# A change to a kernel

A Trainium2 kernel in raw Bass. Each change is traced through the code before it is run; then its result is given, and at the end why.

## The inputs

From the reference program:

~~~python
D_MODEL = 1024
BATCH = 1
SEQ = 256
DEPTH = 1
HEAD_DIM = 64
SWA_Q_HEADS = 8
SWA_KV_HEADS = 2
SWA_GROUP = SWA_Q_HEADS // SWA_KV_HEADS
WINDOW = 128
FOX_HEADS = 4
MLA_HEADS = 4
MLA_Q_RANK = 256
MLA_KV_RANK = 128
MLA_NOPE_DIM = 64
MLA_ROPE_DIM = 32
MLA_V_DIM = 64
ROPE_THETA = 10000.0
REL_BUCKETS = 32
REL_MAX_DIST = 128
D_FF = 2816
CONV_WIDTH = 3
Q_BLOCK = 128
EPS = 1e-6
NEG_INF = -1e30
SWA_WIDTH = SWA_Q_HEADS * HEAD_DIM
FOX_WIDTH = FOX_HEADS * HEAD_DIM
MLA_WIDTH = MLA_HEADS * MLA_V_DIM
MIX_WIDTH = SWA_WIDTH + FOX_WIDTH + MLA_WIDTH
SWA_COLS = (SWA_Q_HEADS + 2 * SWA_KV_HEADS) * HEAD_DIM
FOX_COLS = 3 * FOX_HEADS * HEAD_DIM + FOX_HEADS
MLA_COLS = MLA_Q_RANK + MLA_KV_RANK + MLA_ROPE_DIM
IN_COLS = SWA_COLS + FOX_COLS + MLA_COLS
MLA_QK_DIM = MLA_NOPE_DIM + MLA_ROPE_DIM
DEPTH_2 = 2
N_SB_HEADS = 8
N_MOBA_HEADS = 8
N_ATT_HEADS = N_SB_HEADS + N_MOBA_HEADS
ATT_W = N_ATT_HEADS * HEAD_DIM
SB_QBLOCK = 128
MOBA_BLOCK = 256
MOBA_TOPK = 3
NEG = -1e30
def setup_inputs(seed=0):
    out = dict(first_inputs(seed))
    for name, value in second_inputs(seed + 1).items():
        if name != "x":
            out[name + "_2"] = value
    return out
def setup_inputs(seed=0):
    import zlib
    import numpy as np
    out = dict(_drawn_inputs(seed))
    spreads = {}
    factors = {'swa_sinks': 3.27, 'conv_b': 2.961, 'ret_gn_2': 4.108}
    for name, (base, spread) in spreads.items():
        noise = np.random.default_rng([zlib.crc32(name.encode()), seed]).standard_normal(out[name].shape)
        drawn = base * np.exp(spread * noise) if base else spread * noise
        out[name] = __import__('jax').numpy.asarray(drawn.astype(out[name].dtype))
    for name, factor in factors.items():
        out[name] = (out[name] * factor).astype(out[name].dtype)
    return out
~~~

## The kernel

This version passes the check below. Parts that the changes do not touch are left out, as marked.

~~~python
import math
from contextlib import ExitStack
import concourse.bass as bass
import numpy as np
from concourse import mybir
F32 = mybir.dt.float32
F32R = mybir.dt.float32r
ACT = mybir.ActivationFunctionType
ALU = mybir.AluOpType
P = 128
S = 256
D = 1024
DT = D // P
# ... lines 14 to 16 left out
EPS = 1e-6
# ... lines 18 to 21 left out
BUCKETS, MAX_DIST, WINDOW = 32, 128, 128
BAND = 384
RET_H, RET_DV = 4, 512
THETA = 10000.0
RAW_SLOTS, SPLIT_SLOTS = 4, 2
CHUNK = 2048
# ... lines 28 to 34 left out
LAT0, LAT1, KA, QA0, ROWS0, ROWS1, MLA, QA1, QF, KF = range(10)
# ... lines 36 to 43 left out
class Phase:
    def __init__(self, name, n, kt, nb, per_unit, chunk0, unit0):
        self.name, self.n, self.kt, self.nb, self.per_unit = name, n, kt, nb, per_unit
        self.chunk0, self.unit0 = chunk0, unit0
# ... lines 48 to 54 left out
    def halves(self, c):
        n = self.size(c)
        if self.name == "w_in" and c == MLA:
            at = 2 * 3 * P
        elif self.name == "w_in" and c in (ROWS0, ROWS1):
            at = n // 2
        else:
            at = n // 2 if n // P % 2 == 0 else (n // P + 1) // 2 * P
        if c == 1 and self.name in FOLLOWS_DOWN:
            at = (HALF + 1) // 2 * P
        return (0, at), (at, n)
def lay_out_phases():
    out, chunk, unit = {}, 0, 0
    for name, n, kt, nb, per in PHASES:
        ph = out[name] = Phase(name, n, kt, nb, per, chunk, unit)
        chunk, unit = chunk + n, unit + ph.units
    return out
PH = lay_out_phases()
# ... lines 73 to 75 left out
    for ph in ORDER:
# ... lines 77 to 86 left out
    for at, steps_, f in ADA_STEPS:
# ... lines 88 to 92 left out
COLS = {}
# ... lines 94 to 101 left out
ARENA = 17152
ADA0 = ARENA - 2 * CHUNK
EARLY = [("y", 2048), ("sq", 2048)]
# ... lines 105 to 107 left out
FFN = EARLY + [("u", 1024), ("g", 512), ("hid", 512)]
ATT2 = [("q", 2048), ("k", 2048), ("v", 2048)] + TAB2 + [("z", 384 * 8), ("s", 1152)]
RET = [("q", 2048), ("k", 2048), ("v", 4096)] + TAB3 + [("inner", 1536), ("t", 2048), ("sq", 1024), ("g", 2048), ("rb", S)]
# ... lines 111 to 113 left out
class Step:
    def __init__(self, j, i=None):
        self.j, self.i = j, i
    def n(self, f):
        if self.i is None:
            return f(self.j)
        by = f(self.j + UNROLL) - f(self.j)
        return self.i * by + f(self.j) if by else f(self.j)
# ... lines 122 to 132 stand in the diff
    return sum(NORM_GROUPS[norm])
def scaled_before(norm):
    return sum(norm_tiles(i) for i in range(norm))
def tiles_before(norm):
    return sum(norm_tiles(i) for i in SPLITS if i < norm)
def groups_before(norm):
    return sum(len(NORM_GROUPS[i]) for i in range(norm))
def gathered_before(norm):
    return sum(additions(i, n) for i in range(norm) for n in NORM_GROUPS[i])
DEFERRED = (FFNPRE, L0, L0F, L1, L1F)
DEFERRED_CHUNKS = 3
ROW_STAGE = {FFNPRE: 0, L0: 1}
ZW = S + 2
# ... lines 146 to 153 stand in the diff
def group_of(norm, k):
    at = 0
    for g, n in enumerate(NORM_GROUPS[norm]):
# ... lines 157 to 164 left out
MLA_OUT, SWA_OUT, FOX_OUT = range(3)
# ... lines 166 to 169 left out
def build(nc, dram):
    ctx = ExitStack()
    with ctx:
        def sb(name, n, dt=F32, parts=P):
            return ctx.enter_context(nc.sbuf_tensor(name, [parts, n], dt))
        def sem(name):
            return ctx.enter_context(nc.semaphore(name))
        raw = [sb(f"raw{i}", CHUNK) for i in range(RAW_SLOTS)]
        w_hi = [sb(f"w_hi{i}", CHUNK, F32R) for i in range(SPLIT_SLOTS)]
        w_lo = [sb(f"w_lo{i}", CHUNK, F32R) for i in range(SPLIT_SLOTS)]
        h_hi, h_lo = sb("h_hi", DT * ZW, F32R), sb("h_lo", DT * ZW, F32R)
# ... lines 181 to 183 left out
        ident, ones = sb("ident", P), sb("ones", S)
# ... lines 185 to 188 left out
        stat, warm, row_stat = sb("stat", 32), sb("warm", 16), sb("row_stat", 32)
# ... lines 190 to 202 left out
            return out
        e0, a1, ff, a2, rt = parts(EARLY), parts(ATT1), parts(FFN), parts(ATT2), parts(RET, ARENA)
        a2["e"] = arena[:, ADA0:ADA0 + 3072]
# ... lines 206 to 211 stand in the diff
        kn_at = sum(n for _, n in ATT1[:[name for name, _ in ATT1].index("kn")])
        kn_and_v = arena[:, kn_at + S:kn_at + 3 * S]
        a1["mixed"], a1["sq"] = (arena[:, ADA0 + 2 * D + i * RING * S:ADA0 + 2 * D + (i + 1) * RING * S] for i in range(2))
        def col(name, j, n=1, rows=P):
            o = COLS[name][0]
            return cols[0:rows, o + j:o + j + n]
        psum = [ctx.enter_context(nc.psum_tensor(f"psum{i}", [P, 512], F32)) for i in range(8)]
        lin, sco, tra, att = psum[0:2], psum[2:4], psum[4:6], psum[6:8]
        ssum = sco[0][:, 0:6]
        turned, side = tra, att[1]
        def sums_bank(i):
# ... lines 223 to 229 stand in the diff
        hi_ready, split_ready, half_done = sem("hi_ready"), sem("split_ready"), sem("half_done")
        row_done = sem("row_done")
        lin_free = [sem(f"lin_free{i}") for i in range(2)]
        mla_units, v_rows, gate_turned = sem("mla_units"), sem("v_rows"), sem("gate_turned")
        rows_done, row_sq, row_copied, row_ms, row_root, row_diag, row_turned, row_x = (sem(n) for n in (
            "rows_done", "row_sq", "row_copied", "row_ms", "row_root", "row_diag", "row_turned", "row_x"))
        settled_conv, settled_qk = sem("settled_conv"), sem("settled_qk")
        mix_sq, mix_sum, mix_ms, mix_root, mix_fac, mix_hh, mix_tiles = (sem(n) for n in (
            "mix_sq", "mix_sum", "mix_ms", "mix_root", "mix_fac", "mix_hh", "mix_tiles"))
        mix_part, mla_scaled, swa_left, row_y = (sem(n) for n in ("mix_part", "mla_scaled", "swa_left", "row_y"))
# ... lines 240 to 251 stand in the diff
        x_gains, pool_tiles, rbc_twin = sem("x_gains"), sem("pool_tiles"), sem("rbc_twin")
        dve_chain, act_chain = sem("dve_chain"), sem("act_chain")
        rot_ready, rot_done, f_in, f_ln, f_ready = (sem(n) for n in (
            "rot_ready", "rot_done", "f_in", "f_ln", "f_ready"))
        scores, scores_read, exps, probs, trans, trans_out, pv, att_out, o_hi, o_tiles = (sem(n) for n in (
            "scores", "scores_read", "exps", "probs", "trans", "trans_out", "pv", "att_out", "o_hi", "o_tiles"))
        z_ready, z_masked, z_neg, z_exp, z_ln, lm_ready, z_sum, z_sticks, stick = (sem(n) for n in (
            "z_ready", "z_masked", "z_neg", "z_exp", "z_ln", "lm_ready", "z_sum", "z_sticks", "stick"))
        conv_in, conv_tap, gelu_ready, hid_ready, hid_hh, hid_tiles = (sem(n) for n in (
# ... lines 261 to 279 left out
        def mod_col(layer, which, k):
            return mod[:, 48 * layer + 8 * which + k:48 * layer + 8 * which + k + 1]
# ... lines 282 to 288 stand in the diff
        }
        for i, layer, which in ((L0, 0, 0), (L0F, 0, 3), (L1, 1, 0), (L1F, 1, 3)):
            NORM[i] = (x[:, :], e0["sq"], e0["y"],
                       lambda k, i=i: gscale[:, 8 * (L0, L0F, L1, L1F).index(i) + k:8 * (L0, L0F, L1, L1F).index(i) + k + 1],
                       lambda k, layer=layer, which=which: mod_col(layer, which, k), hh, hl)
# ... lines 294 to 403 left out
        def out_ready(eng, c, first, r, n):
            if (r, n) == (1, 1):
                eng.wait_ge(half_done, 2 * (PH["w_out"].chunk0 + c + 1))
# ... lines 407 to 409 left out
        def turned_rows(k):
            return (tra + att)[k // 2][:, k % 2 * S:k % 2 * S + S]
        row_diag_of = lambda r: diag[:, (4 + r) * P:(5 + r) * P]
        def rotated(r):
            return a2["q" if r < 2 else "k"][:, (4 + r % 2 * 2) * S:(6 + r % 2 * 2) * S]
# ... lines 415 to 427 stand in the diff
                if f(step.j) >= 2:
                    sp.wait_ge(ada_out, step.n(lambda c: f(c) - 1))
                sp.dma_start(ada_raw[slot], dram["ada"][bass.ds(step.n(lambda c: f(c) * P), P), :]).then_inc(ada_in[slot], 16)
            def weights_of(ph):
                def load(step):
                    chunk = ph.chunk0 + step.j
                    slot, n = chunk % RAW_SLOTS, ph.size(step.j)
                    if chunk >= RAW_SLOTS:
                        sp.wait_ge(split_ready, step.n(lambda c: 2 * (ph.chunk0 + c - RAW_SLOTS + 1)))
                    src = dram[ph.name][bass.ds(step.n(lambda c: c * P), P), 0:n]
                    sp.dma_start(raw[slot][:, 0:n], src).then_inc(raw_in[slot], 16)
                return load
            def phase(ph):
                load = weights_of(ph)
                def one(step):
                    if ph.name != "w_in" or step.j:
# ... lines 444 to 449 stand in the diff
                        sp.wait_ge(h_tiles, tiles_before(FFNPRE))
                        sp.dma_start(arena[:, TAB2_AT:TAB2_AT + dram["tab2"].shape[1]], dram["tab2"]).then_inc(tab2_in, 16)
                    if ph.name == "gu1" and step.j == 9:
                        sp.wait_ge(h_tiles, tiles_before(FINAL))
                        sp.wait_ge(ada_out, ada_before("gu1", 0))
                        sp.dma_start(cond_silu, dram["cond"]).then_inc(cond_in, 16)
# ... lines 456 to 476 left out
        def _(pool):
            added = [0]
            def add_squares(i):
                sq, k0 = NORM[i][1], 0
# ... lines 481 to 489 left out
            def hidden(step):
# ... lines 491 to 497 left out
                nc.gpsimd.tensor_tensor(hid_lo[:, cut], hid, hid_hi[:, cut].bitcast(F32), ALU.subtract).then_inc(hid_tiles, 1)
            def remainder(base):
                def one(step):
# ... lines 501 to 503 left out
                    nc.gpsimd.tensor_tensor(hid_lo[:, cut], ff["hid"][:, S * (j % 2):S * (j % 2) + S], hid_hi[:, cut].bitcast(F32),
                                            ALU.subtract).then_inc(hid_tiles, 1)
# ... lines 506 to 521 stand in the diff
                pool.wait_ge(rbc_copied, deferred_before(i) + 1)
                ph = PH[AHEAD[i]]
                for c in range(DEFERRED_CHUNKS):
                    for b in range(2):
                        if b == 0:
                            pool.wait_ge(first_left, DEFERRED_CHUNKS * deferred_before(i) + c + 1)
                        else:
                            pool.wait_ge(lin_free[(ph.unit0 + c) % 2], (ph.unit0 + c) // 2 + 1)
# ... lines 530 to 536 stand in the diff
                if i in (L0F, L1F):
                    steps(pool, FT, 2, 0, remainder(FT if i == L0F else 2 * FT))
                if i == L1:
                    for h in range(RET_H):
                        pool.wait_ge(ret_sq, 2 * h + 2)
                        nc.gpsimd.tensor_tensor(rt["sq"][:, 0:512], rt["sq"][:, 0:512], rt["sq"][:, 512:1024], ALU.add)\
                            .then_inc(ret_added, 1)
                        pool.wait_ge(ret_added, 2 * h + 1)
                        nc.gpsimd.tensor_tensor(rt["sq"][:, 0:S], rt["sq"][:, 0:S], rt["sq"][:, S:2 * S], ALU.add).then_inc(ret_added, 1)
# ... lines 546 to 554 left out
        def _(act):
            chain = [0]
            def link(ins):
                chain[0] += 1
                ins.then_inc(act_chain, 1)
                act.wait_ge(act_chain, chain[0])
            def hi(chunk, step=None, ph=None, ahead=None):
                if chunk >= CHUNKS or chunk in SPLIT_AHEAD.values() and ahead is None:
                    return
                of, c = phase_of(chunk)
# ... lines 565 to 575 left out
            def square(i, k=0, n=1, src=None):
                to, at = NORM[i][1], slice(k * S, (k + n) * S)
                nc.scalar.activation(to[:, at], NORM[i][0][:, at] if src is None else src, ACT.Square).then_inc(sq_ready, n)
            def warm_root(i):
                nc.scalar.activation(warm[:, i:i + 1], ones[:, 0:1], ACT.Sqrt)
            def root(i):
                n = 2 * len(NORM_GROUPS[i])
                act.wait_ge(ms_ready, nth(i))
                nc.scalar.activation(stat[:, 6:6 + n], stat[:, 0:n], ACT.Sqrt).then_inc(root_ready, 1)
            def round_tile(i, k):
                _, _, tmp, _, shift, dst, _ = NORM[i]
                cut = slice(k * S, (k + 1) * S)
                act.wait_ge(t_ready, scaled_before(i) + k + 1)
                if shift(k) is None:
                    ins = nc.scalar.activation(dst[:, cut], tmp[:, cut], ACT.Copy)
                else:
                    ins = nc.scalar.activation(dst[:, cut], tmp[:, cut], ACT.Identity, bias=shift(k))
                ins.then_inc(hh_ready, 1)
            def round_h(i):
                for k in range(norm_tiles(i)):
                    round_tile(i, k)
# ... lines 597 to 623 stand in the diff
            def exp_pair(p):
                for h in range(2):
                    n = 2 * p + h
# ... lines 627 to 651 left out
            def scale_mla():
                act.wait_ge(mix_fac, 1)
                units_done(act, out_unit(OUT_SWA, 0, 0))
                for r in range(2):
                    nc.scalar.activation(mix_rows[:, r * D:(r + 1) * D], mix_rows[:, r * D:(r + 1) * D], ACT.Identity,
                                         scale=mix_factor(MLA_OUT, r)).then_inc(mla_scaled, 1)
# ... lines 658 to 1155 left out
        def _(pe):
# ... lines 1157 to 1160 left out
            def weights(chunk, step, ph):
                pe.wait_ge(split_ready, step.n(lambda c: 2 * (ph.chunk0 + c) + 1))
                s = chunk % SPLIT_SLOTS
                return w_hi[s], w_lo[s]
            def second_half(ph, step):
                pe.wait_ge(split_ready, step.n(lambda c: 2 * (ph.chunk0 + c) + 2))
            def by_feature(ph, step, first_tiles=None, rhs=None, k0=lambda c: 0, midway=None, free=True):
                j = step.j
                f = lambda c: (c + ph.per_unit) // ph.per_unit - 1
                whi, wlo = weights(ph.chunk0 + j, step, ph)
# ... lines 1171 to 1175 left out
                cut2 = ph.halves(j)[1][0] // P
# ... lines 1177 to 1179 left out
                half_at = 0
                for n, (b, k) in enumerate(order):
# ... lines 1182 to 1184 left out
                    if at >= cut2 and half_at == 0:
                        half_at = 1
# ... lines 1187 to 1197 left out
            def by_wide_row(ph, c, midway=None, rhs=(h_hi, h_lo), k0=0, hooks={}):
                weights_of = weights(ph.chunk0 + c, Step(c), ph)
                whi, wlo = weights_of
                first, c0 = c % 2 == 0, c - c % 2
                for r in range(2):
# ... lines 1203 to 1207 left out
                    for k in range(4):
# ... lines 1209 to 1214 left out
                        nc.tensor.matmul(bank[:, :], rhs[0][:, t:t + P], whi[:, w], start=first and k == 0, stop=False,
                                         skip_group_check=True)
                        nc.tensor.matmul(bank[:, :], rhs[0][:, t:t + P], wlo[:, w], start=False, stop=False, skip_group_check=True)
                        ins = nc.tensor.matmul(bank[:, :], rhs[1][:, t:t + P], whi[:, w], start=False, stop=not first and k == 3,
                                               skip_group_check=True)
# ... lines 1220 to 1223 left out
            def keep_busy(n, bank=tra[1]):
                for _ in range(n):
                    nc.tensor.matmul(bank[:, 0:S], busy[:, 0:P], busy[:, :], start=True, stop=True)
            def sums(i, wait=0, bank=tra[1], first=True, last=True):
                sq, k0, added = NORM[i][1], 0, gathered_before(i)
                keep_busy(wait, bank)
                for g, n in enumerate(NORM_GROUPS[i]):
# ... lines 1231 to 1245 stand in the diff
                                                   skip_group_check=True)
                    k0 += n
                if last:
                    ins.then_inc(ssum_ready, 1)
            def spread(i):
                for g in range(len(NORM_GROUPS[i])):
                    for r in range(2):
                        pe.wait_ge(diag_ready, 2 * (groups_before(i) + g) + r + 1)
                        at = slice((2 * g + r) * P, (2 * g + r + 1) * P)
                        ins = nc.tensor.matmul(spread_bank(i, g)[:, r * P:(r + 1) * P], ones[:, 0:P], diag[:, at], start=True, stop=True)
                ins.then_inc(rbc_ready, 1)
            def norm(i, wait=8, chain=14, bank=tra[1]):
                sums(i, wait, bank, first=False)
                keep_busy(chain, bank)
                spread(i)
                for r in range(2):
                    ins = nc.tensor.matmul(tra[0][:, r * P:(r + 1) * P], ones[:, 0:P], diag[:, r * P:(r + 1) * P], start=True, stop=True)
                ins.then_inc(rbc_twin, 1)
# ... lines 1264 to 1287 stand in the diff
                    order.sort(key=lambda o: o[1])
# ... lines 1289 to 1309 stand in the diff
                    bank = lin[r]
                    if c == ROWS0:
                        bank_free(UNIT_OF[c] + r)
                    for k in range(4):
# ... lines 1314 to 1320 left out
                        ins = nc.tensor.matmul(out, h_lo[:, t:t + P], whi[:, w], start=False, stop=c == ROWS1 and k == 3,
                                               skip_group_check=True)
# ... lines 1323 to 1361 left out
            def sum_pair(p):
# ... lines 1363 to 1365 left out
                for r in range(2):
                    g, at = 2 * mix_group(PAIR_TILE[p]) + r, p % RING * S + r * P
                    ins = nc.tensor.matmul(side[:, g:g + 1], a1["sq"][:, at:at + P], ones[:, 0:1],
# ... lines 1369 to 1375 stand in the diff
                pe.wait_ge(tab1_in, 16)
                units_done(pe, 2)
                rotate(tra[0], a1["perm"], a1["kr"]).then_inc(rot_ready, 1)
            features(ph, KA, bank_free(2), 1, DT, hooks={4: rotate_keys})
            sums(LATENT)
# ... lines 1381 to 1389 left out
            whi, wlo = weights(MLA, Step(MLA), ph)
# ... lines 1391 to 1671 left out
            HOOKS = {
# ... lines 1673 to 1750 left out
                    ins = nc.tensor.matmul(ssum[:, r:r + 1], rt["sq"][:, r * P:r * P + P], ones[:, 0:1],
                                           start=r == 0, stop=r == 1, skip_group_check=True)
# ... lines 1753 to 1780 left out
        def _(dve):
            chain = [0]
            def link(ins):
                chain[0] += 1
                ins.then_inc(dve_chain, 1)
                dve.wait_ge(dve_chain, chain[0])
            tt, stt, ts = nc.vector.tensor_tensor, nc.vector.scalar_tensor_tensor, nc.vector.tensor_scalar
            def lo(chunk, step=None, ph=None, ahead=None):
                if chunk >= CHUNKS or chunk in SPLIT_AHEAD.values() and ahead is None:
                    return
                of, c = phase_of(chunk)
                at = (lambda f: f(chunk)) if step is None else (lambda f: step.n(lambda c: f(ph.chunk0 + c + 1)))
                s = chunk % SPLIT_SLOTS
                for half, (a, b) in enumerate(of.halves(c)):
                    if ahead in (0, 1) and half != ahead:
                        continue
                    dve.wait_ge(hi_ready, at(lambda k: 2 * k + half + 1))
                    tt(w_lo[s][:, a:b], raw[chunk % RAW_SLOTS][:, a:b], w_hi[s][:, a:b].bitcast(F32), ALU.subtract)\
                        .then_inc(split_ready, 1)
            def rstd(i):
                sizes = NORM_GROUPS[i]
                n = 2 * len(sizes)
                dve.wait_ge(ssum_ready, nth(i))
                for g, nt in enumerate(sizes):
# ... lines 1805 to 1811 stand in the diff
                for c in range(n):
                    ts(diag[:, c * P:(c + 1) * P], ident[:, :], stat[:, 24 + c:25 + c], -0.5, ALU.mult, ALU.mult).then_inc(diag_ready, 1)
# ... lines 1814 to 1824 left out
            def scale_tiles(i, then):
                dve.wait_ge(rbc_ready, nth(i))
                n = norm_tiles(i)
                for k in range(n + 1):
                    if k < n:
                        scale_tile(i, k).then_inc(t_ready, 1)
                    if k:
                        then(k - 1)
            def tiles_of(i):
                _, _, tmp, _, shift, hi_, lo_ = NORM[i]
                def rest_of(k):
                    cut = slice(k * S, (k + 1) * S)
                    dve.wait_ge(hh_ready, tiles_before(i) + k + 1)
                    if shift(k) is None:
# ... lines 1839 to 1851 stand in the diff
                    meanwhile()
                tiles_of(i)
# ... lines 1854 to 1861 left out
            def row_residual(ph, i, gain_):
                stage = ROW_STAGE[i]
                dve.wait_ge(row_sq, 4 * (stage + 1))
                stt(row_stat[:, 0:2], row_stat[:, 28:30], EPS, row_stat[:, 30:32], ALU.add, ALU.add).then_inc(row_ms, 1)
                refine(row_root, stage + 1, row_stat, 2)
                for r in range(2):
                    ts(row_diag_of(r), ident[:, :], row_stat[:, 24 + r:25 + r], -0.5, ALU.mult, ALU.mult).then_inc(row_diag, 1)
                def rest_of(k):
# ... lines 1870 to 1875 stand in the diff
                    cut = slice(k * S, (k + 1) * S)
                    stt(x[:, cut], turned_rows(k), gain_(k), x[:, cut], ALU.mult, ALU.add).then_inc(row_x, 1)
                    if k:
                        rest_of(k - 1)
                rest_of(DT - 1)
            def piece(step, f):
                slot = f(step.j) % 2
                sums, o = ada_sums[:, 2 * slot:2 * slot + 2], COLS["ada_b"][0]
# ... lines 1884 to 1889 left out
                tt(mod[:, bass.ds(step.n(lambda c: 2 * f(c)), 2)], sums, cols[:, bass.ds(step.n(lambda c: o + 2 * f(c)), 2)],
                   ALU.add).then_inc(ada_out, 1)
            def pieces(name, step):
# ... lines 1893 to 1915 stand in the diff
                link(tt(v3(tile, nt), v3(tile, nt), over(cos, nt), ALU.mult))
                tmp = ROT_TMP[n]
                link(tt(v3(tmp, nt), v3(rot, nt), over(sin, nt), ALU.mult))
                tt(tile, tile, tmp, ALU.add).then_inc(rot_done, 1)
# ... lines 1920 to 2073 left out
                def rest_of(k):
                    cut = slice(k * S, (k + 1) * S)
                    dve.wait_ge(hh_ready, tiles_before(i) + k + 1)
                    if shift(k) is None:
                        ins = tt(lo_[:, cut], tmp[:, cut], hi_[:, cut].bitcast(F32), ALU.subtract)
                    else:
                        ins = stt(lo_[:, cut], tmp[:, cut], shift(k), hi_[:, cut].bitcast(F32), ALU.add, ALU.subtract)
                    ins.then_inc(h_tiles, 1)
# ... lines 2082 to 2445 left out
def tables():
# ... lines 2447 to 2451 left out
    earlier = (key < query).astype(f32)
# ... lines 2453 to 2475 left out
    onehot = np.zeros((BUCKETS + 1, BAND), f32)
    onehot[:BUCKETS] = (np.arange(BUCKETS)[:, None] == bucket[None, :]) & inside[None, :]
    onehot[BUCKETS] = np.where(inside, 0.0, NEG)
# ... lines 2479 to 2495 left out
def lay_out(i):
# ... lines 2497 to 2512 left out
        return np.concatenate([chunk(c) for c in range(w.shape[1] // 256)], 0)
    def pad(a, n):
        return np.concatenate([a, np.zeros(a.shape[:-1] + (n - a.shape[-1],), f32)], -1)
    def columns(v):
# ... lines 2517 to 2522 stand in the diff
    w = i["w_in"][0]
    a, f, m = w[:, :768], w[:, 768:1540], w[:, 1540:]
    w_in = [chunks(m[:, :256], 256), blocks(np.concatenate([m[:, 256:384], np.tile(m[:, 384:416], (1, 4))], 1)),
# ... lines 2526 to 2542 left out
    def halves(w):
        a = w.reshape(2, HALF, P, DT, P).transpose(3, 0, 2, 1, 4)
        return np.ascontiguousarray(a).reshape(2 * DT * P, HALF * P)
    arrays["up"] = blocks(paired(i["w_up"][0]))
    arrays["down"] = row_chunks(i["w_down"][0])
    at = [D * part + D // 2 * kind for kind in range(2) for part in range(2)]
# ... lines 2549 to 2564 left out
    rel = np.concatenate([i["rel_bias"][:, heads], np.ones((1, 8), f32)], 0)
# ... lines 2566 to 2577 left out
def program(nc, arrays):
    dram = {n: nc.dram_tensor(f"in_{n}", a.shape, F32, kind="ExternalInput").ap() for n, a in arrays.items()}
    dram["out"] = nc.dram_tensor("out_0", (P, DT * S), F32, kind="ExternalOutput").ap()
    band = nc.dram_tensor("band", (8, BAND), F32, kind="Internal")
    rows = nc.dram_tensor("band_rows", (P, 8 * BAND), F32, kind="Internal")
# ... lines 2583 to 2586 left out
def kernel(**inputs):
    import concourse.bacc as bacc
    from concourse.bass_utils import run_bass_kernel_spmd
    arrays = lay_out({n: np.asarray(a) for n, a in inputs.items()})
# ... lines 2591 to 2594 left out
~~~

## The check

Each version is built for the chip and then run in the instruction-level simulator with its race detector on. The run must end, and the outputs must be finite and agree with the reference within bounds. A version can fail by a data race, a semaphore race, a deadlock, NaN or inf, wrong values, a read of memory that it has not written, or a refusal by the build. The simulator fills memory that was never written with NaN and refuses most reads of bytes that still belong to an earlier tile.

## Change 1, to the kernel above

~~~diff
--- before.py
+++ after.py
@@ -122,11 +122,11 @@
 def steps(eng, n, lead, tail, body):
     for c in range(n):
         body(Step(c))
-NORM_GROUPS = [[8], [2, 1], [], [], [], [8], [], [8], [8], [8], [8], [8]]
+NORM_GROUPS = [[], [2, 1], [], [], [], [8], [], [8], [8], [8], [8], [8]]
 PRE, LATENT, GROUP, GROUP_F, POST, FFNPRE, FFNPOST, L0, L0F, L1, L1F, FINAL = range(12)
 AHEAD = {FFNPRE: "up", L0: "qkv", L0F: "gu0", L1: "ret_in", L1F: "gu1"}
 SPLIT_AHEAD = {norm: PH[name].chunk0 + 1 for norm, name in AHEAD.items()}
-SPLITS = [PRE, LATENT, FFNPRE, L0, L0F, L1, L1F]
+SPLITS = [LATENT, FFNPRE, L0, L0F, L1, L1F]
 def nth(norm):
     return sum(bool(NORM_GROUPS[i]) for i in range(norm + 1))
 def norm_tiles(norm):
@@ -146,8 +146,6 @@
 def deferred_before(norm):
     return sum(i < norm for i in DEFERRED)
 def additions(norm, n):
-    if norm == PRE:
-        return 0
     if norm in DEFERRED:
         return 5 if norm == L0F else 6
     return max(n - 1 - 3, 0)
@@ -206,6 +204,11 @@
         s2 = (a2["s"][:, 0:768], arena[:, ADA0 + 3072:ADA0 + 3840])
         a2["rot"] = diag[:, 0:2 * S]
         rt["rot"] = rt["t"][:, 0:2 * S]
+        x_rows, row_h = e0["sq"], e0["y"]
+        def row_part(of, r, n):
+            return of[:, r * D + n * 512:r * D + (n + 1) * 512]
+        def turned_x(k):
+            return (tra + att)[k // 2][:, k % 2 * S:k % 2 * S + S]
         band, onehot = arena[0:8, 4096:4096 + BAND], arena[0:BUCKETS + 1, 4096 + BAND:4096 + 2 * BAND]
         a1["gate"] = a1["lat"][:, 0:2 * S]
         mix_rows = arena[:, ADA0:ADA0 + 2 * D]
@@ -223,7 +226,7 @@
             return {LATENT: side, FFNPRE: att[0], L0: att[0]}.get(i, sco[0])[:, 0:6]
         def spread_bank(i, g):
             return {LATENT: side, FFNPRE: att[1], L0: att[1]}.get(i, sco[1])[:, g * S:(g + 1) * S]
-        x_in = [sem(f"x_in{i}") for i in range(2)]
+        x_in, x_rows_in = sem("x_in"), [sem(f"x_rows_in{i}") for i in range(2)]
         cols_in, tab1_in, tab2_in, tab3_in = (sem(n) for n in ("cols_in", "tab1_in", "tab2_in", "tab3_in"))
         onehot_in, ident_in, band_out, bias_in, y_out = sem("onehot_in"), sem("ident_in"), sem("band_out"), sem("bias_in"), sem("y_out")
         raw_in = [sem(f"raw_in{i}") for i in range(RAW_SLOTS)]
@@ -240,12 +243,14 @@
         ada_in = [sem(f"ada_in{i}") for i in range(2)]
         ada_sum, ada_out, cond_in, cond_ready = (sem(n) for n in ("ada_sum", "ada_out", "cond_in", "cond_ready"))
         ones_filled, band_ps, band_ready = sem("ones_filled"), sem("band_ps"), sem("band_ready")
-        sq_ready, ssum_ready, pre_added = sem("sq_ready"), sem("ssum_ready"), sem("pre_added")
+        sq_ready, ssum_ready = sem("sq_ready"), sem("ssum_ready")
+        pre_sq, pre_ms, pre_root, pre_factor, pre_turned, pre_hh, pre_tiles = (sem(n) for n in (
+            "pre_sq", "pre_ms", "pre_root", "pre_factor", "pre_turned", "pre_hh", "pre_tiles"))
+        pre_first_row, pre_rows = sem("pre_first_row"), sem("pre_rows")
         ms_ready, root_ready = sem("ms_ready"), sem("root_ready")
         diag_ready, rbc_ready, t_ready = sem("diag_ready"), sem("rbc_ready"), sem("t_ready")
         hh_ready, h_tiles, x_tiles = sem("hh_ready"), sem("h_tiles"), sem("x_tiles")
-        odd_tiles = sem("odd_tiles")
-        first_in, first_hi, first_lo = sem("first_in"), sem("first_hi"), sem("first_lo")
+        first_in, first_hi, first_lo = [sem(f"first_in{q}") for q in range(2)], sem("first_hi"), sem("first_lo")
         gain_ready, z_shift_hi, z_shift_lo, z_hh, z_tiles = (sem(n) for n in ("gain_ready", "z_shift_hi", "z_shift_lo", "z_hh", "z_tiles"))
         rbc_copied, first_left, settled, first_products = (sem(n) for n in ("rbc_copied", "first_left", "settled", "first_products"))
         sq_added, busy_ready = sem("sq_added"), sem("busy_ready")
@@ -282,7 +287,6 @@
         hh, hl = h_hi[:, 0:DT * S], h_lo[:, 0:DT * S]
         no_shift = lambda k: None
         NORM = {
-            PRE: (x[:, :], e0["sq"], e0["y"], lambda k: col("pre", k), no_shift, hh, hl),
             LATENT: (a1["lat"], a1["s"], a1["lat"], lambda k: col("qlat", k) if k < 2 else col("kvlat", 0), no_shift, hid_hi, hid_lo),
             FFNPRE: (x[:, :], e0["sq"], e0["y"], lambda k: col("ffnpre", k), no_shift, hh, hl),
             FINAL: (x[:, :], e0["sq"], e0["y"], lambda k: col("final", k), None, None, None),
@@ -415,13 +419,14 @@
         block = ctx.enter_context(nc.Block())
         @block.sync
         def _(sp):
-            for k in (0, DT // 2):
-                cut = slice(k * S, (k + DT // 2) * S)
-                sp.dma_start(x[:, cut], dram["x"][:, cut]).then_inc(x_in[2 * k // DT], 16)
+            for r in range(2):
+                cut = slice(r * D, (r + 1) * D)
+                sp.dma_start(x_rows[:, cut], dram["x_rows"][:, cut]).then_inc(x_rows_in[r], 16)
             sp.dma_start(ident[:, :], dram["ident"]).then_inc(ident_in, 16)
             sp.dma_start(cols[:, :], dram["cols"]).then_inc(cols_in, 16)
-            sp.dma_start(onehot, dram["onehot"]).then_inc(onehot_in, 16)
-            for (a, b), landed in ((PH["w_in"].halves(LAT0)[0], first_in), (PH["w_in"].halves(LAT0)[1], raw_in[0])):
+            for a, b, landed in ((0, 512, first_in[0]), (512, 1024, first_in[1]), (1024, 2048, raw_in[0])):
+                if a == 512:
+                    sp.dma_start(onehot, dram["onehot"]).then_inc(onehot_in, 16)
                 sp.dma_start(raw[0][:, a:b], dram["w_in"][0:P, a:b]).then_inc(landed, 16)
             def load_ada(step, f):
                 slot = f(step.j) % 2
@@ -444,6 +449,8 @@
                         load(step)
                     if ph.name == "w_in" and step.j == 1:
                         sp.dma_start(cond_silu, dram["cond"]).then_inc(cond_in, 16)
+                    if ph.name == "w_in" and step.j == 4:
+                        sp.dma_start(x[:, :], dram["x"]).then_inc(x_in, 16)
                     if ph.name == "w_in" and step.j == 2:
                         sp.dma_start(arena[:, TAB1_AT:TAB1_AT + dram["tab1"].shape[1]], dram["tab1"]).then_inc(tab1_in, 16)
                     if ph.name == "up" and step.i is None and step.j == 5:
@@ -506,16 +513,8 @@
                 return one
             pool.wait_ge(band_ready, 1)
             pool.dma_start(dram["band"], band).then_inc(band_out, 16)
-            def odd_rest(k):
-                cut = slice(k * S, (k + 1) * S)
-                pool.wait_ge(hh_ready, k + 1)
-                nc.gpsimd.tensor_tensor(h_lo[:, cut], e0["y"][:, cut], h_hi[:, cut].bitcast(F32), ALU.subtract).then_inc(odd_tiles, 1)
-            odd_rest(1)
-            odd_rest(3)
             pool.wait_ge(band_out, 16)
             pool.dma_start(dram["band_rows"], dram["band_repeat"]).then_inc(band_out, 16)
-            odd_rest(5)
-            odd_rest(7)
             pool.wait_ge(band_out, 32)
             pool.dma_start(v3(a1["bias"], 8), dram["band_skew"]).then_inc(bias_in, 16)
             def settle(i):
@@ -530,7 +529,7 @@
                         nc.gpsimd.tensor_tensor(settled_tile(i, c, b), settled_tile(i, c, b), rbc_copy(i), ALU.mult)\
                             .then_inc(settled, 1)
             for i in range(len(NORM_GROUPS)):
-                if i != PRE and NORM_GROUPS[i]:
+                if NORM_GROUPS[i]:
                     add_squares(i)
                 if i in DEFERRED:
                     settle(i)
@@ -597,27 +596,38 @@
             act.wait_ge(ones_filled, 1)
             warm_root(PRE)
             nc.scalar.activation(busy[:, :], ones[:, :], ACT.Copy).then_inc(busy_ready, 1)
-            for k in (0, 2):
-                act.wait_ge(x_in[0], 16)
-                square(PRE, k, 2)
-            act.wait_ge(x_in[1], 16)
-            nc.scalar.activation(e0["sq"][:, 4 * S:6 * S], x[:, 4 * S:6 * S], ACT.Square).then_inc(sq_ready, 4)
+            for r in range(2):
+                act.wait_ge(x_rows_in[r], 16)
+                nc.scalar.activation(row_part(row_h, r, 0), row_part(x_rows, r, 0), ACT.Square, scale=D ** -0.5,
+                                     accum_out=row_stat[:, 28 + r:29 + r]).then_inc(pre_sq, 1)
             def first_quarter(q):
-                return nc.scalar.activation(w_hi[0][:, q * 512:(q + 1) * 512], raw[0][:, q * 512:(q + 1) * 512], ACT.Copy)
-            act.wait_ge(first_in, 16)
-            first_quarter(0).then_inc(first_hi, 1)
-            root(PRE)
-            first_quarter(1).then_inc(hi_ready, 1)
+                nc.scalar.activation(w_hi[0][:, q * 512:(q + 1) * 512], raw[0][:, q * 512:(q + 1) * 512], ACT.Copy)\
+                    .then_inc(hi_ready if q % 2 else first_hi, 1)
+            def round_turned(k):
+                act.wait_ge(pre_turned, k + 1)
+                nc.scalar.activation(h_hi[:, k * S:(k + 1) * S], turned_x(k), ACT.Identity, scale=col("pre", k)).then_inc(pre_hh, 1)
+            act.wait_ge(pre_ms, 1)
+            nc.scalar.activation(row_stat[:, 6:8], row_stat[:, 0:2], ACT.Sqrt).then_inc(pre_root, 1)
+            act.wait_ge(pre_factor, 1)
+            nc.scalar.activation(row_part(row_h, 0, 0), row_part(x_rows, 0, 0), ACT.Identity, scale=row_stat[:, 24:25]).then_inc(pre_first_row, 1)
+            act.wait_ge(first_in[0], 16)
+            first_quarter(0)
+            act.wait_ge(cols_in, 16)
+            round_turned(0)
+            round_turned(1)
+            act.wait_ge(first_in[1], 16)
+            first_quarter(1)
+            round_turned(2)
+            round_turned(3)
+            act.wait_ge(raw_in[0], 16)
+            first_quarter(2)
             act.wait_ge(band_ps, 1)
-            nc.scalar.activation(band, tra[0][0:8, 0:BAND], ACT.Copy).then_inc(band_ready, 1)
-            round_tile(PRE, 0)
-            act.wait_ge(raw_in[0], 16)
-            first_quarter(2).then_inc(first_hi, 1)
-            round_tile(PRE, 1)
-            round_tile(PRE, 2)
-            first_quarter(3).then_inc(hi_ready, 1)
-            for k in range(3, DT):
-                round_tile(PRE, k)
+            nc.scalar.activation(band, sco[0][0:8, 0:BAND], ACT.Copy).then_inc(band_ready, 1)
+            round_turned(4)
+            round_turned(5)
+            first_quarter(3)
+            round_turned(6)
+            round_turned(7)
             hi(LAT1)
             act.wait_ge(cond_in, 16)
             nc.scalar.activation(cond_silu, cond_silu, ACT.Silu).then_inc(cond_ready, 1)
@@ -1231,15 +1241,11 @@
                     gathered = additions(i, n)
                     added += gathered
                     todo = [k0] + list(range(k0 + 1 + gathered, k0 + n))
-                    if i == PRE:
-                        todo = [4, 5, 0, 1]
                     for k in todo[:-1] * first + todo[-1:] * last:
                         pe.wait_ge(sq_ready, scaled_before(i) + k + 1)
-                        if i == PRE and k == 0:
-                            pe.wait_ge(pre_added, 1)
                         if gathered and k == k0:
                             pe.wait_ge(sq_added, added)
-                        opens = k == (todo[0] if i == PRE else 0)
+                        opens = k == 0
                         for r in range(2):
                             ins = nc.tensor.matmul(sums_bank(i)[:, 2 * g + r:2 * g + r + 1], sq[:, k * S + r * P:k * S + r * P + P], ones[:, 0:1],
                                                    start=opens and r == 0, stop=k0 + n == norm_tiles(i) and k == todo[-1] and r == 1,
@@ -1264,24 +1270,29 @@
             def rotate(bank, perm, src):
                 return nc.tensor.matmul(bank[:, 0:S], perm, src, start=True, stop=True)
             pe.wait_ge(busy_ready, 1)
-            keep_busy(20)
-            pe.wait_ge(ones_filled, 1)
-            sums(PRE)
+            keep_busy(20, sco[1])
+            pe.wait_ge(ident_in, 16)
+            def turn_x(k):
+                for r in range(2):
+                    if r == 0 and k < 4:
+                        pe.wait_ge(pre_first_row, 1)
+                    else:
+                        pe.wait_ge(pre_rows, 1 if k < 4 else 2 + r)
+                    ins = nc.tensor.transpose(turned_x(k)[:, r * P:(r + 1) * P], row_h[:, r * D + k * P:r * D + (k + 1) * P], ident[:, :])
+                ins.then_inc(pre_turned, 1)
+            turn_x(0)
+            turn_x(1)
             pe.wait_ge(cols_in, 16)
             pe.wait_ge(onehot_in, 16)
-            nc.tensor.matmul(tra[0][0:8, 0:BAND], col("rel", 0, 8, BUCKETS + 1), onehot, start=True, stop=True).then_inc(band_ps, 1)
-            keep_busy(6)
-            spread(PRE)
-            keep_busy(8)
+            nc.tensor.matmul(sco[0][0:8, 0:BAND], col("rel", 0, 8, BUCKETS + 1), onehot, start=True, stop=True).then_inc(band_ps, 1)
+            turn_x(2)
+            turn_x(3)
             def bank_free(unit):
                 if unit >= 2:
                     pe.wait_ge(lin_free[unit % 2], unit // 2)
                 return lin[unit % 2]
-            def features(ph, c, bank, nb, kt, rhs=(h_hi, h_lo), first_tiles=None, hooks={}, whole=True, odd=None):
-                if odd is None:
-                    whi, wlo = weights(ph.chunk0 + c, Step(c), ph)
-                else:
-                    whi, wlo = w_hi[0], w_lo[0]
+            def features(ph, c, bank, nb, kt, rhs=(h_hi, h_lo), first_tiles=None, hooks={}, whole=True):
+                whi, wlo = weights(ph.chunk0 + c, Step(c), ph)
                 cut2, blocks, half_at = ph.halves(c)[1][0] // P, nb * kt, 0
                 order = [(b, k) for b in range(nb) for k in range(kt)]
                 if first_tiles is not None:
@@ -1289,21 +1300,38 @@
                 for n, (b, k) in enumerate(order):
                     if n in hooks:
                         hooks[n]()
-                    at = b * kt + k if odd is None else n
-                    if odd is not None and n % 4 == 0:
-                        pe.wait_ge(split_ready if n % 8 else first_lo, n // 8 + 1)
-                    elif odd is None and at >= cut2 and half_at == 0:
+                    at = b * kt + k
+                    if at >= cut2 and half_at == 0:
                         half_at = 1
                         second_half(ph, Step(c))
-                    if first_tiles is not None and b == 0 and odd is not None and k % 2:
-                        pe.wait_ge(odd, k // 2 + 1)
-                    elif first_tiles is not None and b == 0:
+                    if first_tiles is not None and b == 0:
                         pe.wait_ge(first_tiles[0], first_tiles[1] + k + 1)
                     cut, t = slice(at * P, at * P + P), slice(k * S, (k + 1) * S)
                     ins = three(bank[:, b * S:(b + 1) * S], (whi[:, cut], wlo[:, cut]), rhs[0][:, t], rhs[1][:, t],
                                 start=n == 0, stop=whole and n == blocks - 1)
                     if at in (cut2 - 1, blocks - 1):
                         ins.then_inc(half_done, 1)
+            def first_features(bank):
+                for k in range(DT):
+                    if 0 < k < 5:
+                        turn_x(k + 3)
+                    t = slice(k * S, (k + 1) * S)
+                    for b in range(2):
+                        at, q = 2 * k + b, k // 2
+                        cut, out = slice(at * P, at * P + P), bank[:, b * S:(b + 1) * S]
+                        if at % 4 == 0:
+                            pe.wait_ge(hi_ready if q % 2 else first_hi, q // 2 + 1)
+                        if b == 0:
+                            pe.wait_ge(pre_hh, k + 1)
+                        nc.tensor.matmul(out, w_hi[0][:, cut], h_hi[:, t], start=at == 0, stop=False, skip_group_check=True)
+                        if at % 4 == 0:
+                            pe.wait_ge(split_ready if q % 2 else first_lo, q // 2 + 1)
+                        nc.tensor.matmul(out, w_lo[0][:, cut], h_hi[:, t], start=False, stop=False, skip_group_check=True)
+                        if b == 0:
+                            pe.wait_ge(pre_tiles, k + 1)
+                        ins = nc.tensor.matmul(out, w_hi[0][:, cut], h_lo[:, t], start=False, stop=at == 2 * DT - 1, skip_group_check=True)
+                        if at in (DT - 1, 2 * DT - 1):
+                            ins.then_inc(half_done, 1)
             def value_rows(c, after):
                 whi, wlo = weights(ph.chunk0 + c, Step(c), ph)
                 for r in range(2):
@@ -1369,7 +1397,7 @@
                                            start=p == 0 and r == 0, stop=p in (5, 7) and r == 1, skip_group_check=True)
                 ins.then_inc(mix_sum, 1)
             ph = PH["w_in"]
-            features(ph, LAT0, bank_free(0), 2, DT, first_tiles=(h_tiles, 0), odd=odd_tiles)
+            first_features(bank_free(0))
             features(ph, LAT1, bank_free(1), 2, DT)
             def rotate_keys():
                 pe.wait_ge(band_ready, 1)
@@ -1805,7 +1833,7 @@
                     ins = ts(stat[:, 2 * g:2 * g + 2], sums_bank(i)[:, 2 * g:2 * g + 2], 1.0 / (nt * P), EPS, ALU.mult, ALU.add)
                 ins.then_inc(ms_ready, 1)
                 refine(root_ready, nth(i), stat, n)
-                if i:
+                if nth(i) > 1:
                     dve.wait_ge(rbc_ready, nth(i) - 1)
                 else:
                     dve.wait_ge(ident_in, 16)
@@ -1839,13 +1867,8 @@
                         ins = tt(lo_[:, cut], tmp[:, cut], hi_[:, cut].bitcast(F32), ALU.subtract)
                     else:
                         ins = stt(lo_[:, cut], tmp[:, cut], shift(k), hi_[:, cut].bitcast(F32), ALU.add, ALU.subtract)
-                    ins.then_inc(h_tiles, 2 if i == PRE else 1)
-                def then(k):
-                    if i != PRE or k % 2 == 0:
-                        rest_of(k)
-                    if i == PRE and k in (1, 3):
-                        first_quarter(2 + k // 2)
-                scale_tiles(i, then)
+                    ins.then_inc(h_tiles, 1)
+                scale_tiles(i, rest_of)
             def norm_h(i, meanwhile=None):
                 rstd(i)
                 if meanwhile:
@@ -1870,6 +1893,8 @@
                     dve.wait_ge(z_hh, DT * deferred_before(i) + k + 1)
                     stt(z_cut(i, k, 1), x[:, k * S:(k + 1) * S], gains(i, k), z_cut(i, k, 0).bitcast(F32), ALU.mult, ALU.subtract)\
                         .then_inc(z_tiles, 1)
+                if i == FFNPRE:
+                    dve.wait_ge(x_in, 16)
                 for k in range(DT):
                     if k % 2 == 0:
                         dve.wait_ge(row_turned, DT // 2 * stage + k // 2 + 1)
@@ -1893,23 +1918,34 @@
                 for m in range(ada_here(name, step.j)):
                     piece(step, lambda c, m=m: ada_before(name, c) + m)
             nc.vector.memset(ones[:, :], 1.0).then_inc(ones_filled, 1)
-            sq = e0["sq"]
-            dve.wait_ge(x_in[1], 16)
-            link(tt(sq[:, 1536:2048], x[:, 1536:2048], x[:, 1536:2048], ALU.mult))
-            dve.wait_ge(sq_ready, 2)
-            link(tt(sq[:, 0:512], sq[:, 0:512], sq[:, 1536:2048], ALU.add))
-            dve.wait_ge(sq_ready, 4)
-            tt(sq[:, 0:512], sq[:, 0:512], sq[:, 512:1024], ALU.add).then_inc(pre_added, 1)
-            dve.wait_ge(x_in[0], 16)
+            for r in range(2):
+                dve.wait_ge(x_rows_in[r], 16)
+                own = row_part(x_rows, r, 1)
+                ins = nc.vector.tensor_tensor_reduce(row_part(row_h, r, 1), own, own, 1.0 / D, 0.0, ALU.mult, ALU.add,
+                                                     row_stat[:, 30 + r:31 + r])
+            link(ins)
+            dve.wait_ge(pre_sq, 2)
+            stt(row_stat[:, 0:2], row_stat[:, 28:30], EPS, row_stat[:, 30:32], ALU.add, ALU.add).then_inc(pre_ms, 1)
+            m, s, a, factor = row_stat[:, 0:2], row_stat[:, 12:14], row_stat[:, 18:20], row_stat[:, 24:26]
+            dve.wait_ge(pre_root, 1)
+            link(nc.vector.reciprocal(s, row_stat[:, 6:8]))
+            link(stt(a, s, -0.5, m, ALU.mult, ALU.mult))
+            link(tt(a, a, s, ALU.mult))
+            stt(factor, a, 1.5, s, ALU.add, ALU.mult).then_inc(pre_factor, 1)
+            dve.wait_ge(pre_factor, 1)
+            for r, n in ((1, 0), (0, 1), (1, 1)):
+                ts(row_part(row_h, r, n), row_part(x_rows, r, n), factor[:, r:r + 1], 1.0, ALU.mult, ALU.mult).then_inc(pre_rows, 1)
             def first_quarter(q):
                 dve.wait_ge(hi_ready if q % 2 else first_hi, q // 2 + 1)
                 tt(w_lo[0][:, q * 512:(q + 1) * 512], raw[0][:, q * 512:(q + 1) * 512], w_hi[0][:, q * 512:(q + 1) * 512].bitcast(F32),
                    ALU.subtract).then_inc(split_ready if q % 2 else first_lo, 1)
-            first_quarter(0)
-            rstd(PRE)
             dve.wait_ge(cols_in, 16)
-            first_quarter(1)
-            tiles_of(PRE)
+            for k in range(DT):
+                if k % 2 == 0:
+                    first_quarter(k // 2)
+                cut = slice(k * S, (k + 1) * S)
+                dve.wait_ge(pre_hh, k + 1)
+                stt(h_lo[:, cut], turned_x(k), col("pre", k), h_hi[:, cut].bitcast(F32), ALU.mult, ALU.subtract).then_inc(pre_tiles, 1)
             def rotary(n, tile, cos, sin, nt):
                 dve.wait_ge(rot_ready, n + 1)
                 rot = ROT_BANK[n][:, 0:nt * S]
@@ -2517,6 +2553,7 @@
         return np.ascontiguousarray(v.reshape(-1, P).T)
     arrays = tables()
     arrays["cond"] = np.tile(i["c_2"][0], (P, 1))
+    arrays["x_rows"] = np.ascontiguousarray(i["x"][0].reshape(2, P, D).transpose(1, 0, 2)).reshape(P, 2 * D)
     arrays["x"] = np.ascontiguousarray(i["x"][0].T.reshape(DT, P, S).transpose(1, 0, 2)).reshape(P, DT * S)
     order = np.concatenate([np.r_[j * HD:(j + 1) * HD, (4 + j) * HD:(5 + j) * HD] for j in range(4)])
     heads = np.array([n // 2 + 4 * (n % 2) for n in range(8)])
~~~

### Trace

1. Hunks in order.
 - `NORM_GROUPS[PRE]` becomes `[]`, and PRE leaves `SPLITS` and `additions`. Counts built from these move.
 - `x_rows = e0["sq"]` and `row_h = e0["y"]`. `turned_x(k)` is half a bank of tra0, tra1, att0, att1.
 - Semaphores: `x_in` becomes one, `x_rows_in` two, `first_in` two, and the `pre_*` set is new. `pre_added` and `odd_tiles` go.
 - `NORM[PRE]` goes.
 - SP loads `x_rows`, three pieces of raw[0], and `x` at w_in step 4.
 - Pool loses `odd_rest`.
 - ACT: squares with accumulation, root, row scaling, `round_turned`, four weight quarters, and the band copy from sco[0].
 - PE: sums/spread of PRE go. `turn_x` and `first_features` come, and `features` loses `odd`.
 - DVE: `rstd` guard, `tiles_of`, an `x_in` wait at FFNPRE, and a new start.
 - Host: `arrays["x_rows"]`.

2. Do the counts still agree? `nth(LATENT)` falls from 2 to 1, and `scaled_before(LATENT)`, `tiles_before(LATENT)` and `groups_before(LATENT)` fall to 0. PRE no longer increments `sq_ready`, `ssum_ready`, `ms_ready`, `root_ready`, `diag_ready`, `rbc_ready`, `t_ready`, `hh_ready` or `h_tiles`. The guard `if nth(i) > 1` sends LATENT to `dve.wait_ge(ident_in, 16)`, so it does not wait for `rbc_ready` 0. The printed counts are consistent.

3. Row statistics. ACT squares x_rows columns 0:512 and 1024:1536 with scale D^-0.5, accumulating in row_stat 28 and 29. DVE reduces columns 512:1024 and 1536:2048 with 1/D into 30 and 31. The last reduce is linked, and DVE waits `pre_sq` 2. The sum plus EPS goes to 0:2. ACT waits `pre_ms` and writes the root to 6:8; DVE waits `pre_root`. Then s = 1/root, a = -0.5·s·m, a·s, and factor = (a+1.5)·s. That is one Newton step for the inverse root, correct in sign. The links separate each same-engine read after write, which the Trainium skill's vector-engine page requires despite the DRAIN. `factor` reaches DVE's own readers through `dve.wait_ge(pre_factor, 1)`. Closed.

4. Scaled rows. The square's scratch output lies in row_h parts (r,0). ACT overwrites (0,0) after `pre_factor`, which follows `pre_sq` 2. DVE overwrites (1,0) after the same count. Its parts (0,1) and (1,1) overwrite its own reduce scratch after the link. `pre_rows` becomes 1, 2, 3 for (1,0), (0,1), (1,1). In `turn_x`, k=0..3 takes r=0 from `pre_first_row` and r=1 from count 1; k=4..7 takes r=0 from 2 and r=1 from 3. Each source 128-column cut lies in its named part. Correct.

5. Orientation. Host reshape(2,P,D).transpose(1,0,2) puts token 128r+p at partition p, columns rD onward. The transpose of row_h[:, rD+128k:+128] gives features on partitions and 128 tokens at turned_x(k)[:, 128r:]. Both operands and the output are fp32, and `ident_in` is waited. A transpose needs no earlier accumulation bit. Closed.

6. Tile splitting. ACT writes h_hi = turned·pre after `cols_in` and `pre_turned` k+1. DVE waits `pre_hh` k+1 and writes turned·pre − h_hi. It has one PSUM tensor input and one SBUF input, so the limit of one PSUM tensor input is kept.

7. Weight quarters. DMA pieces 0:512, 512:1024 and 1024:2048 signal `first_in[0]`, `first_in[1]` and `raw_in[0]`. ACT waits for each before quarters 0, 1 and 2; quarter 3 is in the last piece. `first_hi` is 1 at q0 and 2 at q2; `hi_ready` is 1 at q1 and 2 at q3. DVE uses q//2+1 likewise, and `split_ready` ends at 2. SP's reuse of raw[0] for chunk 4 waits `2 * (4 - 4 + 1)` = 2, met only after q3 has been read.

8. `first_features` by hand.
 - k=0: at=0 waits first_hi 1, pre_hh 1, first_lo 1, pre_tiles 1; at=1 writes the second block with start False, where the bank's bits were cleared by at=0.
 - k=4: turn_x(7), then at=8 waits first_hi 2 and first_lo 2.
 - k=7: at=14 and 15, with stop on 15.
 `half_done` is incremented at 7 and 15, two as before. The host's `chunks(m[:, :256], 256)` gives cut 2k+b, the index the removed sorted order used. Closed.

9. Can the queues block? PE turns 0 and 1, runs the band matmul on cols and onehot, turns 2 and 3, and enters the loop. ACT rounds 0, 1, quarter 1, 2, 3, quarter 2, band, 4, 5, quarter 3, 6, 7. Tiles 4 to 7 are turned during trips k=1..4, needing at most `pre_tiles` 4. DVE's quarters precede tiles 0, 2, 4 and 6. Tile 4 needs turn_x(4), issued after trip 0 only. No cycle.

10. PSUM reuse. `keep_busy(20, sco[1])` stays off the turned banks. The band result in sco[0] is covered by `pe.wait_ge(band_ready, 1)` in `rotate_keys`. LATENT's use of att[1] comes after PE waited `pre_tiles` 8, so both readers of tiles 6 and 7 are finished; the same wait covers the other turned banks.

11. Same-bank traffic at different columns. After `pre_turned` 1, ACT may read tra[0][:, 0:256] while PE writes columns 256:512 for tile 1. DVE reading tile 0 may also meet ACT reading tile 1. The Trainium skill's PSUM page says two engines on one bank × quadrant at once collide on the chip, reads against reads included. No printed wait separates these pairs. Their bytes are disjoint, so a byte-level detector sees no overlap. Whether this check flags disjoint columns is not shown by the code. This is an open risk of B.

12. Arena overlap. The removed `odd_rest` calls also delayed Pool's bias DMA. Now `band_ready` implies only `pre_rows` 1, while DVE still reads x_rows for (0,1) and (1,1). A bias tile inside arena 2048:4096 would race. ATT1's layout is left out, so nothing is established. The tab1 DMA had no y/sq-related wait before and its target is unchanged.

13. Late `x`. Its DMA is issued at step 4, and DVE waits `x_in` 16 before the FFNPRE residual, which reads and rewrites x tile by tile. Later users of those tiles follow `row_x` or DVE order. `ones` on PE is covered by `busy_ready`, since ACT had waited `ones_filled`. The LATENT reciprocal path keeps its own stat columns.

14. Weighing. Arithmetic, counts, layout and queue progress all close. The riskiest new access is the pair of readers of each turned bank. Byte order holds through `pe.wait_ge(pre_tiles, k + 1)` and `dve.wait_ge(pre_hh, k + 1)`, but bank exclusivity does not. A bank conflict or the unseen bias placement would give B. No byte overlap is established in the printed lines, so the forecast leans to a pass with a real reservation.

Verdict before the run: it passes the check (chance of passing: 62 in 100).

### Result

The version failed with a data race.

~~~text
PsumBankConflict: PSUM bank conflict (core 0): Activation READ(psum4) and the earlier PE WRITE(psum4) both use PSUM bank 4, partitions 0-31, and nothing orders them: the earlier instruction is PE instruction #24 and engine Activation is only synchronized with PE instructions through #22.
Prior Instruction I-2903 :  PE Matmult wait:S[pre_rows]>=1 out=[dt.float32@psum4_set+384:[[512, 128], [1, 128]]] in=[dt.float32@ident_set:[[128, 128], [1, 128]], dt.float32@arena_set+1152:[[17152, 128], [1, 128]]] start_tensor_calc=True stop_tensor_calc=True is_transpose=True tile_size=(128, 128) tile_position=(0, 0)  update:S[pre_turned]++1
Current Instruction I-889 : ACT Activation wait:S[pre_turned]>=1 out=[dt.float32r@h_hi_set:[[2064, 128], [1, 256]]] in=[dt.float32@psum4_set:[[512, 128], [1, 256]], 0, dt.float32@cols_set:[[392, 128], [1, 1]], 0] func=ActivationFunctionType.Identity  update:S[pre_hh]++1
~~~

## Trying a fix

Step 11 found it. PE #24, the `pre_rows` transpose at psum4+384, is tile 1's second half; Activation's `pre_turned` 1 orders only through #22. Each two-tile bank needs PE finished, then ACT, before DVE, so both readers must wait for its even count.

~~~diff
--- before.py
+++ after.py
@@ -605,5 +605,5 @@
                     .then_inc(hi_ready if q % 2 else first_hi, 1)
             def round_turned(k):
-                act.wait_ge(pre_turned, k + 1)
+                act.wait_ge(pre_turned, k // 2 * 2 + 2)
                 nc.scalar.activation(h_hi[:, k * S:(k + 1) * S], turned_x(k), ACT.Identity, scale=col("pre", k)).then_inc(pre_hh, 1)
             act.wait_ge(pre_ms, 1)
@@ -1945,5 +1945,5 @@
                     first_quarter(k // 2)
                 cut = slice(k * S, (k + 1) * S)
-                dve.wait_ge(pre_hh, k + 1)
+                dve.wait_ge(pre_hh, k // 2 * 2 + 2)
                 stt(h_lo[:, cut], turned_x(k), col("pre", k), h_hi[:, cut].bitcast(F32), ALU.mult, ALU.subtract).then_inc(pre_tiles, 1)
             def rotary(n, tile, cos, sin, nt):
~~~

Each bank now passes whole from PE to ACT to DVE. The later waits close no cycle: tile 4 needs `pre_turned` 6, reached at the start of trip 2, whose predecessors need only tiles 0 and 1. Tile 6 needs 8, reached at trip 4, before its own waits. Those trips need `pre_tiles` 4 at most. The bias DMA's unseen placement against the row buffers remains the main doubt, since the first fault could hide it. Chance of passing: 80 in 100.

The patched version passed the check.

The run confirms that whole-bank order clears the message and that the later waits close no cycle; it was not run on a chip. The patch cures the fault. It gives up ACT rounding an even tile while PE turns the odd one, and DVE's remainder beside ACT in one bank. Counting `pre_turned` once per bank would be another place for the ACT hunk alone; DVE would still need its wait for the even `pre_hh` count, since ACT reads the odd tile from the same bank. The message names only PE and ACT, and the DVE hunk was not tested alone, so the runs do not show whether the check flags the two readers; the skill page's rule does cover them. The bias doubt rested on the left-out ATT1 layout.

## Why change 1 failed

The deciding rule comes from the Trainium skill's PSUM page and is enforced in the message: two engines may not use one bank × quadrant together, whatever the columns. By that page a chip would be harmed: overlap raises `PSUM_COLLISION` and mostly gives the reader wrong data. How often it overlaps here is not run. In the original kernel PRE's rounding and remainder steps read `e0["y"]` in SBUF, so this pair did not exist.

The trace in hindsight. Step 11 found the exact conflict, but left it as an open risk because the bytes are disjoint. The skill page cited in the same step says a different address in one bank × quadrant still collides, so disjoint columns were no reason to expect a pass. Step 14 made the error: it granted that bank exclusivity does not hold and still leaned to a pass because no bytes overlap. It also ranked the pair of readers as the riskiest access, while the message names PE's write and ACT's read. A printed contrast was available: the row residual also holds two tiles per bank, but waits only at `if k % 2 == 0`, on `DT // 2 * stage + k // 2 + 1`, one count per pair of tiles.

Step 10 checked reuse of the banks by later phases, not the two tiles sharing a bank. Step 12's bias worry was never established; the patched version leaves the printed Pool order and arena names alone, and it passed. The recounted waits of steps 2, 4, 8 and 9 hold for the version they describe.

To carry over. When a change makes ACT or DVE read transposes straight from PSUM tile by tile, check each read against PE's writes and the other reader over the whole 2 KiB bank in every 32-partition quadrant that both touch, not over its columns. A completion count for one half of a bank does not protect against a later write to the other half.
